# A change to a kernel

A Trainium2 kernel in raw Bass. Each change is traced through the code before it is run; then its result is given, and at the end why.

## The inputs

From the reference program:

~~~python
D_MODEL = 1024
BATCH = 1
SEQ = 256
DEPTH = 2
N_A = DEPTH // 2
N_B = DEPTH - N_A
CHUNK = 64
LEFT_CHUNKS = 8
BAND = (LEFT_CHUNKS + 1) * CHUNK
PAD = LEFT_CHUNKS * CHUNK
D_RNN = D_MODEL
LRU_BLOCKS = 8
LRU_BW = D_RNN // LRU_BLOCKS
CONV_W = 4
LRU_C = 8.0
N_HEADS = 16
HEAD_DIM = D_MODEL // N_HEADS
MAX_REL = 2 * CHUNK
MIN_REL = -(CHUNK - 1)
NREL = MAX_REL - MIN_REL + 1
D_FF = 4 * D_MODEL
EPS = 1e-6
DEPTH_2 = 1
MOBA_HEADS = 8
MOBA_HEAD_DIM = 64
MOBA_BLOCK = 256
MOBA_TOPK = 3
MOBA_QCHUNK = 64
SWA_Q_HEADS = 8
SWA_KV_HEADS = 2
SWA_HEAD_DIM = 64
SWA_WINDOW = 128
SWA_BLOCK = 128
MEM_HEADS = 4
MEM_HEAD_DIM = 128
MEM_LEN = 256
NUM_BUCKETS = 32
MAX_EXACT = NUM_BUCKETS // 2
REL_MAX_DISTANCE = 128
N_SELF_HEADS = MOBA_HEADS + SWA_Q_HEADS
FFN_HIDDEN = 2816
CONV_WIDTH = 3
RMS_EPS = 1e-6
MOBA_W = MOBA_HEADS * MOBA_HEAD_DIM
SWA_QW = SWA_Q_HEADS * SWA_HEAD_DIM
SWA_KVW = SWA_KV_HEADS * SWA_HEAD_DIM
MEM_W = MEM_HEADS * MEM_HEAD_DIM
_drawn_inputs = setup_inputs
def setup_inputs(seed=0):
    out = dict(first_inputs(seed))
    for name, value in second_inputs(seed + 1).items():
        if name != "x":
            out[name + "_2"] = value
    return out
def setup_inputs(seed=0):
    import zlib
    import numpy as np
    out = dict(_drawn_inputs(seed))
    spreads = {}
    factors = {'a_b_gate': 8.0,
     'kv_norm': 3.765,
     'k_norm': 8.0,
     'b_norm': 8.0,
     'b_q_norm': 8.0,
     'b_rel_bias': 6.947,
     'norm_ffn_post_2': 7.733,
     'norm_mem_2': 8.0,
     'swa_sinks_2': 33.808,
     'ffn_conv_b_2': 4.705,
     'norm_mix_post_2': 4.293,
     'rel_bias_2': 8.0,
     'w_branch_moba_2': 3.237,
     'w_branch_swa_2': 3.695}
    for name, (base, spread) in spreads.items():
        noise = np.random.default_rng([zlib.crc32(name.encode()), seed]).standard_normal(out[name].shape)
        drawn = base * np.exp(spread * noise) if base else spread * noise
        out[name] = __import__('jax').numpy.asarray(drawn.astype(out[name].dtype))
    for name, factor in factors.items():
        out[name] = (out[name] * factor).astype(out[name].dtype)
    return out
~~~

## The kernel

This version passes the check below. Parts that the changes do not touch are left out, as marked.

~~~python
from contextlib import ExitStack
import numpy as np
import concourse.bass as bass
from concourse import mybir
F32 = mybir.dt.float32
F32R = mybir.dt.float32r
ALU = mybir.AluOpType
ACT = mybir.ActivationFunctionType
AX_X = mybir.AxisListType.X
P = 128
T = 256
TT = T // P
# ... lines 13 to 18 left out
NREL = 192
MASKED = -1.0e30
LRU_C = 8.0
SLOTS = 4
LEAD = 3
UNIT = 2048
U_REC, U_GATE, U_LRU = [0, 1, 3, 5], [2, 4, 6, 8], 7
U_MEMK, U_MEMV, U_ROUT = 9, 11, 13
U_MLP0 = 17
U_K, U_Q, U_V, U_O = 49, 53, 57, 61
# ... lines 29 to 38 left out
G_REC, G_GATE, G_MEMK = [0, 2, 6, 10], [4, 8, 12, 14], 16
# ... lines 40 to 44 left out
def steps_of_units():
    n = []
    for u in range(N_UNITS):
        if u == U_LRU:
# ... lines 49 to 57 left out
            n.append(4 if any(v <= u < v + 2 for v in U_BR) else 2)
        elif u >= U_FFN:
            v = u - U_FFN
            n.append(2 if v < 2 or (v < N_UNITS - U_FFN - 1 and (v - 2) % 3 < 2) else 1)
        else:
            n.append(1)
# ... lines 64 to 73 stand in the diff
SQ_POST = [6, 8]
ROOTS = [2 * i for i in range(9)]
KO = [0, 4, 1, 5, 2, 6, 3, 7]
def bank_of(g):
    if g in [f + i for f in (G_REC[0], G_MLP0, G_MLP1, G_QMB, G_FFN) for i in range(2)]:
# ... lines 79 to 89 left out
def bass_blocks(nc, A, out):
# ... lines 91 to 95 left out
    a_in = A["a_w_in"][0]
    w_in2 = A["w_in_2"][0]
    w_kv = A["w_kv"]
    w_mem = A["w_mem_kv_2"][0]
# ... lines 100 to 102 left out
    w_units += [A["a_w_gate"][0].rearrange("k p n -> p k n"), gate_[3]]
    w_units += [cols(w_mem, KT, 256 * i) for i in range(2)]
    w_units += [rows(w_mem, 512 * i, 4, 512, 512) for i in range(2)]
    w_units += [rows(A["a_w_out"][0], 256 * i) for i in range(4)]
    def mlp_units(layer):
        up = [cols(A["w_up"][layer], KT, 256 * i) for i in range(16)]
        down = [rows(A["w_down"][layer], 256 * i) for i in range(16)]
# ... lines 110 to 115 left out
    w_units += [rows(A["b_w_q"][0], 256 * i) for i in range(4)]
    w_units += [rows(w_kv, 256 * i, 2, D, D) for i in range(4)]
    w_units += [rows(A["b_w_o"][0], 256 * i) for i in range(4)]
# ... lines 119 to 125 left out
    branch = lambda name: [rows(A[name][0], 0, 4, 512 * i, 512) for i in range(2)]
    w_units += gates2(0) + gates2(1) + branch("w_branch_moba_2") + gates2(2)
    w_units += branch("w_branch_swa_2") + branch("w_branch_mem_2")
    w_units += [rows(A["w_out_2"][0], 256 * i) for i in range(4)]
    up2, down2 = A["w_ffn_up_2"][0], A["w_ffn_down_2"][0]
# ... lines 131 to 137 left out
    with ctx:
        def sb(name, shape, dt=F32):
            return ctx.enter_context(nc.sbuf_tensor(name, shape, dt))
        def sem(name):
            return ctx.enter_context(nc.semaphore(name))
        bias_rows = nc.dram_tensor("bias_rows", [32, 384], F32, kind="Internal").ap()
        raw = sb("raw", [P, SLOTS, UNIT])
        whi = sb("whi", [P, SLOTS, UNIT], F32R)
        wlo = sb("wlo", [P, SLOTS, UNIT], F32R)
        res = sb("res", [P, TT, D])
        XA = sb("XA", [P, KT, 2, T], F32R)
# ... lines 149 to 156 left out
        sinks = sb("sinks", [P, 8])
# ... lines 158 to 170 left out
        PS = ctx.enter_context(nc.psum_tensor("PS", [P, 8, 512], F32))
        def area(o, n):
            return arena[:, o:o + n]
        S = [2048 * i for i in range(5)]
# ... lines 175 to 179 left out
        gate = area(S[2], 2048).rearrange("p (k n) -> p k n", k=8)
# ... lines 181 to 208 left out
        erow = area(S[2], 768).rearrange("p (k n) -> p k n", k=2)
        onehot = area(S[3], 384)
        relb = area(S[3] + 512, 16)
        s_landed = [sem(f"landed{i}") for i in range(SLOTS)]
        s_hi = sem("split_hi")
        s_lo = sem("split_lo")
        s_step = sem("pe_steps")
        s_evac = sem("group_evac")
# ... lines 217 to 220 left out
        s_ms, s_rms = sem("meansq_kq"), sem("rootmeansq_kq")
        s_xn, s_xnT = sem("xn_ready"), sem("xn_transposed")
        s_xhi, s_xlo = sem("x_hi"), sem("x_lo")
        s_chain = sem("dve_chain")
        s_achain = sem("act_chain")
# ... lines 226 to 232 stand in the diff
        s_e1, s_eps, s_e2 = sem("rel_rows"), sem("rel_psum"), sem("rel_rows2")
        s_ew = sem("bias_rows_written")
        s_b1l, s_b1 = sem("bias1_loaded"), sem("bias1_masked")
        s_b2l, s_b2 = sem("bias2_loaded"), sem("bias2_masked")
        s_sp0, s_sp1, s_spz, s_cc = sem("softplus_in"), sem("softplus_in2"), sem("softplus_exp"), sem("decay_scale")
# ... lines 238 to 240 left out
        s_a, s_q, s_sq, s_scan, s_gelu, s_y, s_yh, s_yl = (
# ... lines 242 to 263 left out
        def mlp_base(layer):
            return (U_MLP0, G_MLP0, 0) if layer == 0 else (U_MLP1, G_MLP1, 16)
        def out_of(H):
            return H // 2 if H < 32 else 16 + (H - 32)
        def ends_out(H):
# ... lines 269 to 275 stand in the diff
            return PS[:, b:b + 2, P * (k % 4):P * (k % 4) + P]
        def place_of(H):
            if H < 32:
                return prob3[:, H % 3, :], probT3[:, H % 2, :], H % 3
            return prob_me[:, H % 2, :], probT_me[:, H % 2, :], H % 3
        def score_bank(H):
            return 2 + H % 2
        def pt_bank(H):
            return 0 if H < 16 else 4 + H % 2
# ... lines 285 to 290 stand in the diff
        small_loads = []
        def small(dst, src):
            small_loads.append(lambda queue, done=s_small: queue.dma_start(dst, src).then_inc(done, 16))
        def vec(name, row, n):
            src = A[name].rearrange("a n -> (a n)") if len(A[name].shape) == 2 else A[name]
            small(rows_in[row:row + n, 0, :], src.rearrange("(k n) -> k n", n=P))
# ... lines 297 to 304 left out
        small(rows_in[R_CW:R_CW + 32, 0, :], A["a_conv_w"][0].rearrange("w (k n) -> (w k) n", n=P))
        vec("a_lambda", R_LAM, 8)
        small(rows_in[R_BG:R_BG + 16, 0, :], A["a_b_gate"][0].rearrange("b (k n) -> (b k) n", n=P))
        fw = A["ffn_conv_w_2"][0].rearrange("w (k n) -> (w k) n", n=P)
        small(rows_in[0:88, 1, :], fw[0:88])
        small(rows_in[0:44, 2, :], fw[88:132])
        small(rows_in[44:88, 2, :], A["ffn_conv_b_2"][0].rearrange("(k n) -> k n", n=P))
        for r, name in enumerate(("k_norm", "b_q_norm")):
            src = A[name] if r == 0 else A[name][0]
            for half_ in range(2):
                small(rows_in[r:r + 1, 3, 64 * half_:64 * half_ + 64], src.rearrange("(a n) -> a n", a=1))
        @block.sync
        def _(sp):
            sp.dma_start(res[:], A["x"][0].rearrange("(t p) n -> p t n", p=P)).then_inc(s_x, 16)
            def load(u, slot, value):
                if value is not None:
                    sp.wait_ge(s_lo, value)
                dst = raw[:, slot, :].rearrange("p (k n) -> p k n", k=w_units[u].shape[1])
                if u in U_SWQ:
                    for h in range(2):
                        sp.dma_start(dst[:, :, P * h:P * h + P], w_units[u][:, :, h, :]).then_inc(s_landed[slot], 16)
                    return
                sp.dma_start(dst, w_units[u]).then_inc(s_landed[slot], 16)
# ... lines 328 to 334 stand in the diff
                    sp.dma_start(xn, A["mem_2"][0].rearrange("(t p) n -> p t n", p=P)).then_inc(s_mem, 16)
            for t in range(TT):
                sp.wait_ge(s_add, 4 * A_FFN + 2 * t + 2)
                sp.dma_start(out[0, P * t:P * t + P, :], res[:, t, :]).then_inc(s_out, 16)
            sp.wait_ge(s_out, 16 * TT)
        @block.gpsimd
        def _(pool):
            pool.memset(ident[:], 0.0).then_inc(s_ident, 1)
            pool.wait_ge(s_ident, 1)
# ... lines 344 to 354 stand in the diff
                chain[0] += 1
                ins.then_inc(s_pchain, 1)
                pool.wait_ge(s_pchain, chain[0])
            def roots(b):
                for t in range(TT):
                    pool.wait_ge(s_ss, 4 * b + 2 * t + 2)
                    link(pool.tensor_scalar(ss[:, 4 + t:5 + t], ss[:, 2 * t:2 * t + 1], ss[:, 2 * t + 1:2 * t + 2], EPS,
                                            ALU.add, ALU.add))
                    pool.tensor_tensor(rstd[:, t:t + 1], ss[:, 4 + t:5 + t], mhalf[:, 0:1], ALU.pow).then_inc(s_rstd, 1)
            def toeplitz(dst, row0, heads):
# ... lines 365 to 370 stand in the diff
            link(pool.tensor_scalar(cneg[:], sp_a[:], 2.0 / (2 * TERMS + 1), 2.0 / (2 * TERMS - 1), ALU.mult, ALU.add))
            for n in range(TERMS - 2, -1, -1):
                link(pool.tensor_tensor(cneg[:], cneg[:], sp_a[:], ALU.mult))
                link(pool.tensor_scalar(cneg[:], cneg[:], 1.0, 2.0 / (2 * n + 1), ALU.mult, ALU.add))
            link(pool.tensor_tensor(cneg[:], cneg[:], sp_b[:], ALU.mult))
# ... lines 376 to 379 left out
            pool.dma_start(bias_rows[0:16, :], erow[0:16, 0, :]).then_inc(s_ew, 16)
            pool.wait_ge(s_e2, 1)
            pool.dma_start(bias_rows[16:32, :], erow[0:16, 1, :]).then_inc(s_ew, 16)
            for k in range(KT):
# ... lines 384 to 386 left out
                pool.tensor_tensor(XB[:, k, 1, :], xc[:, k, :], XB[:, k, 0, :].bitcast(F32), ALU.subtract)\
# ... lines 388 to 390 left out
                v = ig[:, 4 * h:4 * h + 4, :]
                pool.tensor_tensor(v, v, xc[:, 4 * h:4 * h + 4, :], ALU.mult).then_inc(s_ix, 1)
            pool.wait_ge(s_ew, 32)
            roots(SQ_NORM[2])
            toeplitz(bias1, 0, 16).then_inc(s_b1l, 16)
# ... lines 396 to 401 stand in the diff
            pool.wait_ge(s_b2l, 16)
            pool.affine_select(out=bias1[:, :, 0:P], in_=bias1[:, :, 0:P], compare_op=ALU.is_ge, fill=MASKED,
                               base=1 - P, pattern=[[0, 16], [1, P]], channel_multiplier=1).then_inc(s_b2, 1)
            pool.affine_select(out=bias1[:, 8:16, P:T], in_=bias1[:, 8:16, P:T], compare_op=ALU.is_ge, fill=MASKED,
                               base=P - 2, pattern=[[0, 8], [-1, P]], channel_multiplier=-1).then_inc(s_b2, 1)
            roots(SQ_NORM[5])
            for b in (1, 2):
                if b == 2:
                    pool.wait_ge(s_pv, 36)
                    for i, name in enumerate(("norm_mix_post_2", "norm_ffn_post_2")):
                        pool.dma_start(gpost[:, i, :], A[name][0].partition_broadcast(P)).then_inc(s_gp, 16)
                for k in range(8):
                    g = G_BR[b] + k
                    pool.wait_ge(s_evac, g + 1)
# ... lines 416 to 420 left out
        def _(act):
# ... lines 422 to 426 left out
            def split(u, it=0, units=0, steps=0):
                if u is None or u >= N_UNITS:
                    return
                s = u % SLOTS
                act.wait_ge(s_landed[s], it * (16 * units // SLOTS) + LANDED(u))
                if u >= SLOTS:
                    act.wait_ge(s_step, it * steps + AFTER[u - SLOTS])
                if u in U_SWQ:
                    act.activation(swq(whi, s, 0)[0], swq(raw, s, 0)[1], ACT.Copy)
                    act.activation(swq(whi, s, 1)[0], swq(raw, s, 1)[1], ACT.Copy).then_inc(s_hi, 1)
                    return
                act.activation(whi[:, s, :], raw[:, s, :], ACT.Copy).then_inc(s_hi, 1)
            def evac(g, step, dst, func=ACT.Copy, scale=1.0):
                act.wait_ge(s_step, step)
                act.activation(dst, PS[:, bank_of(g), 0:T], func, scale=scale).then_inc(s_evac, 1)
            def unit_a(u, g, dsts, func=ACT.Copy, scale=1.0):
                split(u + LEAD)
                for m, dst in enumerate(dsts):
                    evac(g + m, BEFORE(u) + m + 1, dst, func, scale)
            def unit_b(u):
                split(u + LEAD)
            def squares(b, src, ready):
                for i, (t, c, bank) in enumerate(pieces()):
                    ready(i)
                    v = PS[:, bank, :] if src is None else src[:, t, 512 * c:512 * c + 512]
                    junk = xn[:, t, 512 * c:512 * c + 512] if src is None else PS[:, bank, :]
# ... lines 453 to 457 left out
            def norm(n, src, outs, ready, bank=0):
                squares(SQ_NORM[n], src, ready)
                norm_hi(n, outs, bank)
            def norm_hi(n, outs, bank=0):
# ... lines 462 to 464 left out
                i = 0
                for X, row in outs:
                    for k in KO:
                        if i >= 2:
                            act.wait_ge(s_xlo, NORM_HI[n] + i - 1)
# ... lines 470 to 476 stand in the diff
            norm_hi(0, [(XA, R_ANORM)])
            split(1)
            split(2)
            act.wait_ge(s_sp0, 1)
            act.activation(sp_b[:], sp_a[:], ACT.Exp, scale=-1.0).then_inc(s_spz, 1)
            def rec_unit(i):
                u, g = U_REC[i], G_REC[i]
                split(u + LEAD)
                for m, k in enumerate((2 * i, 2 * i + 1)):
                    act.wait_ge(s_step, BEFORE(u) + m + 1)
                    v = PS[:, bank_of(g + m), 0:T]
                    act.activation(xrec[:, k, 3:3 + T], v, ACT.Copy)
                    act.activation(xc[:, k, :], v, ACT.Identity, scale=vecs[:, R_CW + 24 + k:R_CW + 25 + k],
                                   bias=vecs[:, R_CB + k:R_CB + k + 1]).then_inc(s_evac, 1)
# ... lines 491 to 494 left out
            def gate_unit(i):
                unit_a(U_GATE[i], G_GATE[i], [gate[:, 2 * i + m, :] for m in range(2)], ACT.Gelu_apprx_tanh)
# ... lines 497 to 501 left out
            conv_hi(1)
            rec_unit(2)
            gate_unit(1)
            conv_hi(2)
            squares(SQ_NORM[1], xn, lambda i: act.wait_ge(s_mem, 16))
# ... lines 507 to 515 stand in the diff
                ins.then_inc(s_lru, 1)
            split(U_GATE[3] + LEAD)
            act.wait_ge(s_lru, 8)
            act.wait_ge(s_cc, 1)
            def decays(h):
                for n in range(4 * h, 4 * h + 4):
                    act.activation(av[:, n, :], rg[:, n, :], ACT.Exp, scale=cneg[:, n:n + 1]).then_inc(s_a, 1)
                for n in range(4 * h, 4 * h + 4):
                    act.activation(rg[:, n, :], rg[:, n, :], ACT.Tanh, scale=cpos[:, n:n + 1]).then_inc(s_a, 1)
            decays(0)
            norm_hi(1, [(XB, R_MEM)], bank=4)
            decays(1)
# ... lines 528 to 535 stand in the diff
            for k in range(2):
                act.wait_ge(s_y, k + 1)
                act.activation(XA[:, 4 * k:4 * k + 4, 0, :], xc[:, 4 * k:4 * k + 4, :], ACT.Copy).then_inc(s_yh, 1)
            unit_b(U_MEMV + 1)
            for i in range(4):
                unit_b(U_ROUT + i)
            def mlp(layer):
                u0, g0, _ = mlp_base(layer)
                st0 = BEFORE(u0)
                def hid(j, it=0):
                    act.wait_ge(s_evac, it * 4 + g0 + 2 * j + 2)
                    act.activation(XB[:, 2 * (j % 2):2 * (j % 2) + 2, 0, :], up[:, j % 2], ACT.Copy).then_inc(s_hh, 1)
                def relu(g, dst, step, it=0):
                    act.wait_ge(s_step, it * 6 + step)
                    act.activation(dst, PS[:, bank_of(g), 0:T], ACT.Relu).then_inc(s_relu, 1)
# ... lines 551 to 569 left out
            for i in range(4):
                unit_b(U_K + i)
# ... lines 572 to 583 left out
            unit_b(U_Q)
            kq_square(0)
            unit_b(U_Q + 1)
            kq_root(0)
            unit_b(U_Q + 2)
            kq_evac(0)
            unit_b(U_Q + 3)
            unit_b(U_V)
            kq_square(1)
            unit_b(U_V + 1)
            kq_root(1)
            unit_b(U_V + 2)
            kq_evac(1)
            unit_b(U_V + 3)
            def values_out():
                act.wait_ge(s_step, AFTER[U_V + 3])
# ... lines 600 to 603 left out
            def exps(H):
# ... lines 605 to 616 left out
                if 24 <= H < 32:
                    ins = act.activation(ssink[:, r, :], snmax[:, r, :], ACT.Exp, bias=sinks[:, H - 24:H - 23])
# ... lines 619 to 625 left out
            def attn_hi(H):
# ... lines 627 to 631 left out
                if o >= 8:
                    if (o - 8) % 4 == 0 and o >= 16:
                        act.wait_ge(s_step, AFTER[U_BR[0] + 1])
                act.activation(X[:, k, 0, :], PS[:, out_bank(H), 0:T], ACT.Copy).then_inc(s_ohi, 1)
            exps(0)
            exps(1)
            values_out()
# ... lines 639 to 649 stand in the diff
            mlp(1)
            norm(5, res, [(XA, R_MIX)], added(A_MLP1))
            two = lambda v, i: [v[:, 2 * i + m, :] for m in range(2)]
            for i in range(2):
                unit_a(U_QKV + i, G_QMB + 2 * i, two(qT_mb, i), scale=0.125)
            for i in range(2):
                unit_a(U_QKV + 2 + i, G_KMB + 2 * i, two(kT_mb, i))
            for i in range(2):
                unit_b(U_QKV + 4 + i)
            for i in range(2):
                unit_a(U_QKV + 6 + i, G_QSW + 2 * i, two(qT_sw, i), scale=0.125)
            unit_a(U_QKV + 8, G_KSW, [kT_sw])
            for i in range(2):
                unit_a(U_QKV + 9 + i, G_QME + 2 * i, two(qT_me, i), scale=float(P) ** -0.5)
            def gates(b, k, H, last):
# ... lines 665 to 668 left out
                evac(G_G2[b] + k, BEFORE(U_G2[b]) + k + 1, g_br[b][:, k, :], ACT.Tanh, 0.5)
# ... lines 670 to 683 left out
            act.wait_ge(s_evac, G_G2[2])
# ... lines 685 to 693 left out
            for i in range(4):
                unit_b(U_OUT2 + i)
            def product(i_product, u_last):
                return lambda i: act.wait_ge(*((s_tok, 3 * i_product + i + 1) if i < 3 else (s_step, AFTER[u_last])))
            squares(SQ_POST[0], None, product(A_OUT2, U_OUT2 + 3))
            norm(6, res, [(XA, R_FFN)], added(A_OUT2))
            def ffn_evac(u, g0, e, j):
                for m in range(2):
                    f, c = 2 * e + m, e * 22 + 2 * j + m
                    act.wait_ge(s_step, BEFORE(u) + m + 1)
                    v = PS[:, bank_of(g0 + m), 0:T]
                    act.activation(fu[:, f, 2:2 + T], v, ACT.Copy)
                    act.activation(fc[:, f, :], v, ACT.Identity, scale=fvec[:, 1, c:c + 1],
                                   bias=fvec[:, 1, 44 + c:45 + c]).then_inc(s_evac, 1)
            for j in range(FFN_STEPS):
# ... lines 709 to 715 left out
                act.activation(fc[:, 0:2, :], fc[:, 0:2, :], ACT.Gelu_apprx_tanh).then_inc(s_gelu2, 1)
# ... lines 717 to 723 left out
        def _(pe):
            def group(g, slot, m, view, ktiles, X, it=0, groups=0, k0=0, xready=None):
                if g >= ring_of(g):
                    pe.wait_ge(s_evac, it * groups + g - ring_of(g) + 1)
                hi, lo = view(whi, slot), view(wlo, slot)
                for i, k in enumerate(KO if ktiles == KT else range(ktiles)):
                    if xready is not None:
                        pe.wait_ge(s_xlo, xready + i + 1)
# ... lines 732 to 735 left out
                ins.then_inc(s_step, 1)
            def have(u, it=0, units=0):
                pe.wait_ge(s_lo, it * units + u + 1)
            def unit_a(u, g, X=XA, xready=None):
                have(u)
                for m in range(2):
                    group(g + m, u % SLOTS, m, W8, KT, X, xready=xready if m == 0 else None)
            def tokens(slot, view, ktiles, X, k0, bank, n, first, last, c0=0, width=512, pieces_=False):
                hi, lo = view(whi, slot), view(wlo, slot)
# ... lines 745 to 748 left out
                if last and pieces_:
# ... lines 750 to 756 left out
                    ins.then_inc(s_step, 1)
# ... lines 758 to 764 left out
                ins.then_inc(s_step, 1)
            def layer_b(u, X, bank=4, pieces_=True, ready=None):
                for i in range(4):
# ... lines 768 to 770 left out
                    tokens((u + i) % SLOTS, W2, 2, X, 2 * i, bank, 2, i == 0, i == 3, pieces_=pieces_)
            def norm_T(n, bank=0):
                for t in range(TT):
                    pe.wait_ge(s_xn, 2 * n + t + 1)
                    for k in range(KT):
                        ins = pe.transpose(PS[:, bank + t + 2 * (k // 4), P * (k % 4):P * (k % 4) + P],
                                           xn[:, t, P * k:P * k + P], ident[:])
# ... lines 778 to 791 stand in the diff
                unit_a(U_REC[2 + i], G_REC[2 + i])
            unit_a(U_GATE[2], G_GATE[2])
            have(U_LRU)
# ... lines 795 to 800 stand in the diff
                    w, wl = W8(whi, s)[:, n, P * e:P * e + P], W8(wlo, s)[:, n, P * e:P * e + P]
                    dst = PS[:, 4 + n % 4, T * e:T * e + T]
                    pe.matmul(dst, w, XB[:, n, 0, :], start=(e == 0), stop=False, skip_group_check=True)
# ... lines 804 to 810 stand in the diff
                unit_a(U_MEMK + i, G_MEMK + 2 * i, X=XB, xready=NORM_HI[1] if i == 0 else None)
            for i in range(2):
                have(U_MEMV + i)
                if i == 0:
                    pe.wait_ge(s_evac, G_MEMK + 2)
                tokens((U_MEMV + i) % SLOTS, W4, 4, XB, 4 * i, 0, 1, i == 0, i == 1)
            layer_b(U_ROUT, XA, ready=lambda i: pe.wait_ge(s_yl, i // 2 + 1))
            def mlp(layer):
                u0, g0, p0 = mlp_base(layer)
                unit_a(u0, g0, xready=NORM_HI[2 if layer == 0 else 4])
                def down(i, j, first=False, last=False, it=0):
                    have(u0 + 2 + 2 * i if not last else u0 + MLP_UNITS - 1, it, 4)
                    pe.wait_ge(s_hl, it * 2 + p0 + j + 1)
                    s = (u0 + 2 + 2 * i if not last else u0 + MLP_UNITS - 1) % SLOTS
                    tokens(s, W2, 2, XB, 2 * (j % 2), 4, 2, first, last, pieces_=True)
                def up_(i, it=0):
                    u = u0 + 1 + 2 * i
                    have(u, it, 4)
                    for m in range(2):
                        group(g0 + 2 * i + 2 + m, u % SLOTS, m, W8, KT, XA, it, 4)
# ... lines 831 to 845 left out
            layer_b(U_K, XA, pieces_=False, ready=lambda i: pe.wait_ge(s_xlo, NORM_HI[3] + (3, 7, 8, 8)[i]))
            pe.wait_ge(s_xlo, NORM_HI[3] + 16)
# ... lines 848 to 858 left out
            for i in range(3):
                have(U_V + i)
                tokens((U_V + i) % SLOTS, W2, 2, XA, 2 * i, 4, 2, i == 0, False)
            kq_T(1)
            have(U_V + 3)
            def score(H):
                bank = score_bank(H)
                if H in (32, 33):
                    pe.wait_ge(s_evac, G_BR[0] + H - 25)
# ... lines 868 to 915 left out
            def part(u, i, k, t, X, opens=False):
                hi, lo = W2(whi, u % SLOTS), W2(wlo, u % SLOTS)
# ... lines 918 to 923 left out
            for k in range(2):
                for t in range(TT):
                    ins = part(U_V + 3, 3, k, t, XA)
# ... lines 927 to 930 left out
            ins.then_inc(s_step, 1)
            for H in range(16):
                if H + 2 < 16:
                    score(H + 2)
                if H >= 4:
                    i, k, t = (H - 4) // 4, (H - 4) // 2 % 2, H % 2
                    if t == 0:
                        have(U_O + i)
                        pe.wait_ge(s_olo, 2 * i + k + 1)
                    ins = part(U_O + i, i, k, t, XB, opens=i == 0 and k == 0)
                    if k and t:
                        ins.then_inc(s_step, 1)
# ... lines 943 to 948 left out
            have(U_O + 3)
            pe.wait_ge(s_olo, 8)
            tokens((U_O + 3) % SLOTS, W2, 2, XB, 6, 4, 2, False, True, pieces_=True)
# ... lines 952 to 954 left out
            for i in range(2):
                unit_a(U_QKV + i, G_QMB + 2 * i, xready=NORM_HI[5] if i == 0 else None)
            for i in range(2):
                unit_a(U_QKV + 2 + i, G_KMB + 2 * i)
            for i in range(2):
                have(U_QKV + 4 + i)
                tokens((U_QKV + 4 + i) % SLOTS, W4, 4, XA, 4 * i, 6, 1, i == 0, i == 1)
            for i in range(2):
                unit_a(U_QKV + 6 + i, G_QSW + 2 * i)
            u = U_QKV + 8
            have(u)
            group(G_KSW, u % SLOTS, 0, W8, KT, XA)
            hi, lo = W8(whi, u % SLOTS), W8(wlo, u % SLOTS)
# ... lines 968 to 973 left out
            ins.then_inc(s_step, 1)
            for i in range(2):
                unit_a(U_QKV + 9 + i, G_QME + 2 * i)
            pe.wait_ge(s_evac, G_QME + 4)
            pe.wait_ge(s_bev, B_VSW + 1)
            def gates(b, k, H, last):
# ... lines 980 to 983 left out
                group(G_G2[b] + k, u % SLOTS, k % 2, W8, KT, XA)
# ... lines 985 to 988 left out
            def branch(b, k):
# ... lines 990 to 993 left out
                group(G_BR[b] + k, u % SLOTS, k % 4, W4, 4, XB, k0=4 * (b % 2))
# ... lines 995 to 1014 left out
            def up2_(j):
                u = U_FFN if j == 0 else U_FFN + 2 + 3 * (j - 1)
                unit_a(u, G_FFN + 4 * j, xready=NORM_HI[6] if j == 0 else None)
                unit_a(u + 1, G_FFN + 4 * j + 2)
            def down2(j):
# ... lines 1020 to 1022 left out
                tokens(u % SLOTS, W2, 2, XB, 2 * (j % 2), 4, 2, j == 0, j == FFN_STEPS - 1, pieces_=True)
# ... lines 1024 to 1029 left out
        def _(dve):
            chain = [0]
            def link(ins):
                chain[0] += 1
                ins.then_inc(s_chain, 1)
                dve.wait_ge(s_chain, chain[0])
            def split(u, it=0, units=0):
                if u is None or u >= N_UNITS:
# ... lines 1038 to 1043 stand in the diff
                                                ALU.subtract)
                    ins.then_inc(s_lo, 1)
                    return
                dve.tensor_tensor(wlo[:, s, :], raw[:, s, :], whi[:, s, :].bitcast(F32), ALU.subtract).then_inc(s_lo, 1)
            def norm(n, src, outs, late=None, bank=0):
                for t in range(TT):
                    dve.wait_ge(s_rstd, ROOTS[SQ_NORM[n]] + t + 1)
                    dve.tensor_scalar(xn[:, t, :], src[:, t, :], rstd[:, t:t + 1], None, ALU.mult).then_inc(s_xn, 1)
                if outs:
                    norm_lo(n, outs, bank, late)
            def norm_lo(n, outs, bank=0, late=None):
                i = NORM_HI[n]
                for o, (X, row) in enumerate(outs):
                    if o == 1:
                        split(late)
                    for k in KO:
# ... lines 1060 to 1062 left out
                        dve.scalar_tensor_tensor(lo, xnT(bank, k), vecs[:, row + k:row + k + 1], hi.bitcast(F32),
                                                 ALU.mult, ALU.subtract).then_inc(s_xlo, 1)
                if late is not None and len(outs) == 1:
                    split(late)
            def add_out(product, u_last):
                for i, (t, c, bank) in enumerate(pieces()):
                    dve.wait_ge(*((s_tok, 3 * product + i + 1) if i < 3 else (s_step, AFTER[u_last])))
# ... lines 1070 to 1082 left out
            dve.tensor_tensor(sp_a[:], lam, sp_c[:], ALU.max).then_inc(s_sp0, 1)
            link(dve.tensor_scalar(sp_c[:], sp_c[:], 0.0, None, ALU.max))
            split(1)
            split(2)
            dve.wait_ge(s_spz, 1)
# ... lines 1088 to 1094 stand in the diff
            dve.wait_ge(s_eps, 1)
            dve.tensor_copy(erow[0:16, 1, :], PS[0:16, 7, 0:384]).then_inc(s_e2, 1)
            def conv(i):
                dve.wait_ge(s_evac, G_REC[i] + 2)
                for w in range(3):
                    for k in (2 * i, 2 * i + 1):
# ... lines 1101 to 1107 left out
            split(U_REC[0] + LEAD)
            conv(0)
            split(U_REC[1] + LEAD)
            conv(1)
            for i in range(2):
                split(U_GATE[i] + LEAD)
                split(U_REC[2 + i] + LEAD)
                conv(2 + i)
            norm(1, xn, [])
            split(U_GATE[2] + LEAD)
            split(U_LRU + LEAD)
            split(U_GATE[3] + LEAD)
# ... lines 1120 to 1129 left out
                dve.wait_ge(s_ix, h + 1)
                link(dve.tensor_tensor(half(ig, h), half(ig, h), half(rg, h), ALU.mult))
                for k in range(4 * h, 4 * h + 4):
                    ins = dve.tensor_tensor_scan(rg[:, k, :], av[:, k, :], ig[:, k, :], 0.0, ALU.mult, ALU.add)
                link(ins)
# ... lines 1135 to 1141 stand in the diff
                dve.wait_ge(s_yh, k + 1)
                dve.tensor_tensor(XA[:, 4 * k:4 * k + 4, 1, :], xc[:, 4 * k:4 * k + 4, :],
                                  XA[:, 4 * k:4 * k + 4, 0, :].bitcast(F32), ALU.subtract).then_inc(s_yl, 1)
            split(U_MEMV + 1 + LEAD)
            dve.wait_ge(s_step, AFTER[U_MEMV + 1])
# ... lines 1147 to 1150 left out
            def mlp(layer):
                u0, g0, p0 = mlp_base(layer)
                def relu2(g, dst, it=0):
                    dve.wait_ge(s_relu, it * 4 + 2 * p0 + g - g0 + 1)
                    dve.scalar_tensor_tensor(dst, PS[:, bank_of(g), 0:T], 0.0, dst, ALU.max, ALU.mult).then_inc(s_evac, 1)
                def hid_lo(j, it=0):
                    dve.wait_ge(s_hh, it * 2 + p0 + j + 1)
                    k = 2 * (j % 2)
                    dve.tensor_tensor(XB[:, k:k + 2, 1, :], up[:, j % 2], XB[:, k:k + 2, 0, :].bitcast(F32),
                                      ALU.subtract).then_inc(s_hl, 1)
# ... lines 1161 to 1180 left out
            def kq_out(r, u_last, bank):
                dve.wait_ge(s_step, AFTER[u_last])
# ... lines 1183 to 1196 left out
            split(U_Q + LEAD)
            kq_out(0, U_K + 3, 4)
            kq_norm(0)
            for i in range(1, 4):
                split(U_Q + i + LEAD)
# ... lines 1202 to 1208 stand in the diff
                bank = score_bank(H)
                dve.wait_ge(s_S, H + 1)
                if H < 32:
                    if H >= 3:
                        dve.wait_ge(s_pt, H - 2)
# ... lines 1214 to 1224 left out
                if 24 <= H < 32:
                    link(dve.tensor_scalar(smax[:, r, :], smax[:, r, :], sinks[:, H - 24:H - 23], None, ALU.max))
# ... lines 1227 to 1236 left out
            def attn_lo(H):
# ... lines 1238 to 1242 left out
                dve.tensor_tensor(X[:, k, 1, :], PS[:, out_bank(H), 0:T], X[:, k, 0, :].bitcast(F32), ALU.subtract)\
                   .then_inc(s_olo, 1)
            dve.wait_ge(s_b1, 1)
            row_max(0)
            row_max(1)
            for H in range(16):
# ... lines 1249 to 1256 stand in the diff
            add_out(A_O, U_O + 3)
            norm(4, res, [(XA, R_MLP + 8)], late=U_O + 3 + LEAD)
            mlp(1)
            norm(5, res, [(XA, R_MIX)], late=U_MLP1 + MLP_UNITS - 1 + LEAD)
            for i in range(6):
                split(U_QKV + i + LEAD)
            dve.wait_ge(s_step, AFTER[U_QKV + 5])
# ... lines 1264 to 1266 left out
            dve.wait_ge(s_step, AFTER[U_QKV + 8])
# ... lines 1268 to 1280 left out
            def branch(b, k):
                g = G_BR[b] + k
                dve.wait_ge(s_step, BEFORE(U_BR[b]) + k + 1)
                dve.wait_ge(s_evac, g)
                if 8 * b + k >= 12:
                    dve.wait_ge(s_sum, 8 * b + k - 11)
                dst = merged[:, k, :] if b == 0 else ubr[:, g % 4, :]
                dve.scalar_tensor_tensor(dst, g_br[b][:, k, :], 1.0, PS[:, bank_of(g), 0:T], ALU.add, ALU.mult)\
                   .then_inc(s_evac, 1)
# ... lines 1290 to 1304 left out
            def merged_lo(k):
                dve.wait_ge(s_mh, k + 1)
                dve.scalar_tensor_tensor(XA[:, 4 * k:4 * k + 4, 1, :], merged[:, 4 * k:4 * k + 4, :], 0.5,
                                         XA[:, 4 * k:4 * k + 4, 0, :].bitcast(F32), ALU.mult, ALU.subtract)\
# ... lines 1309 to 1333 left out
            def conv2(g0, e, j):
                dve.wait_ge(s_evac, g0 + 2)
# ... lines 1336 to 1343 left out
            for j in range(FFN_STEPS):
# ... lines 1345 to 1353 left out
                dve.tensor_tensor(XB[:, k:k + 2, 1, :], fc[:, 0:2, :], XB[:, k:k + 2, 0, :].bitcast(F32),
                                  ALU.subtract).then_inc(s_fl, 1)
# ... lines 1356 to 1358 left out
def bucket_onehot():
# ... lines 1360 to 1364 left out
_INS = ['x', 'a_norm', 'a_w_in', 'a_conv_w', 'a_conv_b', 'a_w_gate', 'a_b_gate', 'a_lambda', 'a_w_out', 'kv_norm',
        'w_kv', 'k_norm', 'b_norm', 'b_w_q', 'b_q_norm', 'b_rel_bias', 'b_w_o', 'mlp_norm', 'w_up', 'w_down', 'mem_2',
        'norm_mix_pre_2', 'norm_mix_post_2', 'norm_ffn_pre_2', 'norm_ffn_post_2', 'norm_mem_2', 'w_in_2', 'rel_bias_2',
        'swa_sinks_2', 'w_mem_kv_2', 'w_branch_moba_2', 'w_branch_swa_2', 'w_branch_mem_2', 'w_out_2', 'w_ffn_up_2',
        'ffn_conv_w_2', 'ffn_conv_b_2', 'w_ffn_down_2']
def kernel(**inputs):
# ... lines 1371 to 1375 left out
    arrays, A = {}, {}
    for name in _INS + ['bucket_onehot']:
        a = bucket_onehot() if name == 'bucket_onehot' else _np.asarray(inputs[name])
        a = _np.ascontiguousarray(a)
        arrays[f"in_{name}"] = a
        A[name] = nc.dram_tensor(f"in_{name}", a.shape, _mybir.dt.from_np(a.dtype), kind="ExternalInput").ap()
    out = nc.dram_tensor("out_0", (1, 256, 1024), _mybir.dt.float32, kind="ExternalOutput").ap()
    bass_blocks(nc, A, out)
    r = _run(nc, [arrays], core_ids=[0])
    return r.results[0]["out_0"]
~~~

## The check

Each version is built for the chip and then run in the instruction-level simulator with its race detector on. The run must end, and the outputs must be finite and agree with the reference within bounds. A version can fail by a data race, a semaphore race, a deadlock, NaN or inf, wrong values, a read of memory that it has not written, or a refusal by the build. The simulator fills memory that was never written with NaN and refuses most reads of bytes that still belong to an earlier tile. The race detector takes semaphore waits and drains, with what follows from them, as order. Queue order serves between TensorE's matmuls and transposes, except in the row-tile case below; on another engine it does not order a compute instruction's write after an earlier compute instruction's read, whatever the distance. It also counts as data races, when nothing orders them, two engines on one PSUM bank and 32-partition quadrant, reads included; two matmuls from different row tiles of one tiling mode into one bank and quadrant; and two Pool instructions in which different Q7 cores both read or both write the same 16 partitions, the cores being counted from each operand's start partition. A wait on an engine's compute instruction covers its earlier compute instructions. Most reads of SBUF or PSUM bytes last written under another tensor's name are refused, padding included.

## Change 1, to the kernel above

~~~diff
--- before.py
+++ after.py
@@ -64,10 +64,11 @@
     return n
 STEPS = steps_of_units()
 AFTER = [sum(STEPS[:u + 1]) for u in range(N_UNITS)]
+AFTER[U_LRU] = AFTER[U_GATE[3]]
 def LANDED(u):
     return 16 * (u // SLOTS + 1) + 16 * sum(v <= u and v % SLOTS == u % SLOTS for v in U_SWQ)
 def BEFORE(u):
-    return AFTER[u - 1] if u else 0
+    return sum(STEPS[:u])
 B_MEMV, B_K, B_Q, B_V, B_VMB, B_VSW = range(6)
 A_ROUT, A_MLP0, A_O, A_MLP1, A_OUT2, A_FFN = range(6)
 SQ_NORM = [0, 1, 2, 3, 4, 5, 7]
@@ -226,7 +227,7 @@
         s_pchain = sem("pool_chain")
         s_const = sem("constants")
         s_ident = sem("identity")
-        s_small, s_tables = sem("small_loads"), sem("pool_loads")
+        s_small, s_small2, s_tables = sem("small_loads"), sem("small_loads_pool"), sem("bias_table_loads")
         s_x = sem("x_loaded")
         s_mem = sem("mem_loaded")
         s_vT, s_vec = sem("vectors_transposed"), sem("vectors_ready")
@@ -269,7 +270,7 @@
             return H >= 32 or H % 2 == 1
         def attn_dst(o):
             return (XB, o) if o < 8 else (XB, (o - 8) % 8)
-        N_SMALL = (11, 11)
+        BY_POOL, BY_SP, BY_ACT = 5, 7, 6
         ubr = area(S[2], 1024).rearrange("p (b n) -> p b n", b=4)
         def xnT(bank, k):
             b = bank + 2 * (k // 4)
@@ -285,6 +286,7 @@
         def out_bank(H):
             return 1 if H < 16 else 6 + out_of(H) % 2
         SPLIT_AT = {1: U_O, 8: U_O + 1, 12: U_O + 2}
+        POOL_SPLIT = [u + LEAD for u in (U_V + 3, U_O, U_O + 1, U_O + 2)]
         def pieces(bank0=4):
             return [(t, c, bank0 + 2 * t + c) for t in range(TT) for c in range(2)]
         NORM_HI = [8 * n + (8 if n > 3 else 0) for n in range(8)]
@@ -328,7 +330,7 @@
             for u in range(N_UNITS):
                 load(u, u % SLOTS, u - SLOTS + 1 if u >= SLOTS else None)
                 if u == 0:
-                    for load_small in small_loads[7:14]:
+                    for load_small in small_loads[BY_POOL:BY_POOL + BY_SP]:
                         load_small(sp)
                 if u == 3:
                     sp.wait_ge(s_xnT, 1)
@@ -344,11 +346,8 @@
             pool.affine_select(out=ident[:], in_=ident[:], compare_op=ALU.not_equal, fill=1.0, base=0,
                                pattern=[[-1, P]], channel_multiplier=1).then_inc(s_ident, 1)
             pool.memset(mhalf[:], -0.5).then_inc(s_const, 1)
-            for load_small in small_loads[:7]:
-                load_small(pool, s_tables)
-            for dst, src in ((erow[0:16, 0, 65:65 + NREL], A["b_rel_bias"][0]), (relb[0:32, :], A["rel_bias_2"]),
-                             (onehot[0:32, :], A["bucket_onehot"]), (sinks[:], A["swa_sinks_2"][0].partition_broadcast(P))):
-                pool.dma_start(dst, src).then_inc(s_tables, 16)
+            for load_small in small_loads[:BY_POOL]:
+                load_small(pool, s_small2)
             pool.wait_ge(s_const, 1)
             chain = [0]
             def link(ins):
@@ -365,6 +364,10 @@
                 src = bass.AP(bias_rows.tensor, row0 * 384 + 1, [[1, P], [384, heads], [1, T]])
                 return pool.dma_start(dst, src)
             roots(SQ_NORM[0])
+            TABLES = ((erow[0:16, 0, 65:65 + NREL], A["b_rel_bias"][0]), (relb[0:32, :], A["rel_bias_2"]),
+                      (onehot[0:32, :], A["bucket_onehot"]), (sinks[:], A["swa_sinks_2"][0].partition_broadcast(P)))
+            for dst, src in TABLES:
+                pool.dma_start(dst, src).then_inc(s_tables, 16)
             pool.wait_ge(s_sp1, 1)
             link(pool.tensor_tensor(sp_a[:], sp_b[:], sp_b[:], ALU.mult))
             TERMS = 9
@@ -396,6 +399,11 @@
             pool.wait_ge(s_b1l, 16)
             pool.memset(bias1[0:CHUNK, :, 0:CHUNK], MASKED).then_inc(s_b1, 1)
             roots(SQ_NORM[3])
+            for u in POOL_SPLIT:
+                pool.wait_ge(s_lo, u)
+                pool.wait_ge(s_hi, u + 1)
+                pool.tensor_tensor(wlo[:, u % SLOTS, :], raw[:, u % SLOTS, :], whi[:, u % SLOTS, :].bitcast(F32),
+                                   ALU.subtract).then_inc(s_lo, 1)
             pool.wait_ge(s_Sfree, 16)
             toeplitz(bias1, 16, 16).then_inc(s_b2l, 16)
             roots(SQ_NORM[4])
@@ -470,7 +478,7 @@
                         act.activation(X[:, k, 0, :].rearrange("p (t n) -> p t n", t=TT), xnT(bank, k), ACT.Copy,
                                        scale=vecs[:, row + k:row + k + 1]).then_inc(s_xhi, 1)
                         i += 1
-            for load_small in small_loads[14:]:
+            for load_small in small_loads[BY_POOL + BY_SP:]:
                 load_small(act)
             squares(SQ_NORM[0], res, lambda i: act.wait_ge(s_x, 16))
             split(0)
@@ -507,9 +515,12 @@
             rec_unit(3)
             gate_unit(2)
             conv_hi(3)
-            split(U_LRU + LEAD)
             for n in range(8):
-                act.wait_ge(s_step, BEFORE(U_LRU) + n + 1)
+                if n == 4:
+                    split(U_LRU + LEAD)
+                    for m in range(2):
+                        evac(G_GATE[3] + m, BEFORE(U_LRU) + 5 + m, gate[:, 6 + m, :])
+                act.wait_ge(s_step, BEFORE(U_LRU) + n + (1 if n < 4 else 3))
                 for e, dst in enumerate((rg, ig)):
                     ins = act.activation(dst[:, n, :], PS[:, 4 + n % 4, T * e:T * e + T], ACT.Sigmoid,
                                          bias=vecs[:, R_BG + 2 * n + e:R_BG + 2 * n + e + 1])
@@ -528,8 +539,7 @@
             for h in range(2):
                 act.wait_ge(s_q, h + 1)
                 act.activation(rg[:, 4 * h:4 * h + 4, :], rg[:, 4 * h:4 * h + 4, :], ACT.Sqrt).then_inc(s_sq, 1)
-            for m in range(2):
-                evac(G_GATE[3] + m, BEFORE(U_GATE[3]) + m + 1, gate[:, 6 + m, :], ACT.Gelu_apprx_tanh)
+            act.activation(gate[:, 6:8, :], gate[:, 6:8, :], ACT.Gelu_apprx_tanh).then_inc(s_gelu, 1)
             for i in range(2):
                 unit_a(U_MEMK + i, G_MEMK + 2 * i, [kT_me[:, 2 * i + m, :] for m in range(2)])
             unit_b(U_MEMV)
@@ -639,11 +649,11 @@
             for H in range(16):
                 if H + 2 < 16:
                     exps(H + 2)
-                if H in SPLIT_AT:
-                    unit_b(SPLIT_AT[H])
                 probs_out(H)
                 if H:
                     attn_hi(H - 1)
+                if H in SPLIT_AT:
+                    unit_b(SPLIT_AT[H])
             attn_hi(15)
             unit_b(U_O + 3)
             norm(4, res, [(XA, R_MLP + 8)], added(A_O))
@@ -778,14 +788,15 @@
                 ins.then_inc(s_xnT, 1)
             pe.wait_ge(s_ident, 2)
             norm_T(0)
-            pe.wait_ge(s_small, 16 * N_SMALL[0])
-            pe.wait_ge(s_tables, 16 * N_SMALL[1])
+            pe.wait_ge(s_small, 16 * (BY_SP + BY_ACT))
+            pe.wait_ge(s_small2, 16 * BY_POOL)
             pe.transpose(PS[:, 6, 0:P], rows_in[:, 0, :], ident[:])
             for r in range(2):
                 pe.transpose(PS[:, 6, P + 88 * r:P + 88 * r + 88], rows_in[0:88, 1 + r, :], ident[0:88, 0:88])
             pe.transpose(PS[:, 6, 384:386], rows_in[0:2, 3, :], ident[0:2, 0:2]).then_inc(s_vT, 1)
+            unit_a(U_REC[0], G_REC[0], xready=NORM_HI[0])
+            pe.wait_ge(s_tables, 16 * 4)
             pe.matmul(PS[0:16, 7, 0:384], relb[0:32, :], onehot[0:32, :], start=True, stop=True).then_inc(s_eps, 1)
-            unit_a(U_REC[0], G_REC[0], xready=NORM_HI[0])
             unit_a(U_REC[1], G_REC[1])
             for i in range(2):
                 unit_a(U_GATE[i], G_GATE[i])
@@ -795,6 +806,8 @@
             s = U_LRU % SLOTS
             for n in range(8):
                 pe.wait_ge(s_cl, n + 1)
+                if n == 4:
+                    unit_a(U_GATE[3], G_GATE[3])
                 if n >= 4:
                     pe.wait_ge(s_lru, n - 3)
                 for e in range(2):
@@ -804,7 +817,6 @@
                     pe.matmul(dst, w, XB[:, n, 1, :], start=False, stop=False, skip_group_check=True)
                     ins = pe.matmul(dst, wl, XB[:, n, 0, :], start=False, stop=(e == 1), skip_group_check=True)
                 ins.then_inc(s_step, 1)
-            unit_a(U_GATE[3], G_GATE[3])
             pe.wait_ge(s_lru, 8)
             norm_T(1, bank=4)
             for i in range(2):
@@ -1038,6 +1050,8 @@
                     return
                 s = u % SLOTS
                 dve.wait_ge(s_hi, it * units + u + 1)
+                if u - 1 in POOL_SPLIT:
+                    dve.wait_ge(s_lo, u)
                 if u in U_SWQ:
                     for j in range(2):
                         ins = dve.tensor_tensor(swq(wlo, s, j)[0], swq(raw, s, j)[1], swq(whi, s, j)[0].bitcast(F32),
@@ -1088,7 +1102,7 @@
             link(dve.tensor_scalar(sp_a[:], sp_b[:], 2.0, None, ALU.add))
             link(dve.reciprocal(sp_a[:], sp_a[:]))
             dve.tensor_tensor(sp_b[:], sp_b[:], sp_a[:], ALU.mult).then_inc(s_sp1, 1)
-            dve.wait_ge(s_tables, 16 * N_SMALL[1])
+            dve.wait_ge(s_tables, 16 * 4)
             dve.tensor_copy(erow[0:16, 0, 0:65], erow[0:16, 0, 65:66].to_broadcast([16, 65])).then_inc(s_e1, 1)
             dve.tensor_copy(erow[0:16, 0, 65 + NREL:384],
                             erow[0:16, 0, 64 + NREL:65 + NREL].to_broadcast([16, 384 - 65 - NREL])).then_inc(s_e1, 1)
@@ -1135,7 +1149,7 @@
             for i in range(2):
                 split(U_MEMK + i + LEAD)
             for h in range(2):
-                dve.wait_ge(s_evac, G_GATE[1 + 2 * h] + 2)
+                dve.wait_ge(*((s_evac, G_GATE[1] + 2) if h == 0 else (s_gelu, 1)))
                 dve.tensor_tensor(half(xc, h), half(rg, h), half(gate, h), ALU.mult).then_inc(s_y, 1)
             split(U_MEMV + LEAD)
             for k in range(2):
@@ -1202,7 +1216,7 @@
             split(U_V + LEAD)
             kq_out(1, U_Q + 3, 0)
             kq_norm(1)
-            for i in range(1, 4):
+            for i in range(1, 3):
                 split(U_V + i + LEAD)
             def row_max(H):
                 pr, _, r = place_of(H)
@@ -1249,8 +1263,6 @@
                 norm_probs(H)
                 if H + 2 < 16:
                     row_max(H + 2)
-                if H in SPLIT_AT:
-                    split(SPLIT_AT[H] + LEAD)
                 if H:
                     attn_lo(H - 1)
             attn_lo(15)
~~~

### Trace

1. The diff, hunk by hunk.
 - AFTER[U_LRU] takes AFTER[U_GATE[3]]; BEFORE sums STEPS.
 - Semaphore s_small2 is added; s_tables narrows to four table loads.
 - N_SMALL becomes BY_POOL, BY_SP, BY_ACT = 5, 7, 6.
 - POOL_SPLIT = units 63, 64, 65, 66.
 - SP, Pool and Act slices of small_loads change; Pool's table DMAs move behind roots(SQ_NORM[0]).
 - Pool writes wlo for POOL_SPLIT and increments s_lo.
 - Act puts split(10) and the two GATE[3] evacuations at n == 4, as Copy; one Gelu over gate[:, 6:8] increments s_gelu.
 - Act's split in the H loop moves behind attn_hi.
 - PE changes its waits, puts the bias matmul (bank 7) after unit_a(U_REC[0]), and puts unit_a(U_GATE[3]) inside the LRU loop.
 - DVE drops splits 63 to 66, waits on s_lo in split(67), waits for 64 on s_tables, and waits on s_gelu.

2. Step counts. U_LRU = 7 and U_GATE[3] = 8. With B = BEFORE(7), PE posts B+1 to B+4 for n = 0..3, then B+5 and B+6 for groups 14 and 15, then B+7 to B+10. Act waits for B+n+1 when n < 4, B+5 and B+6 in the evacuations, and B+n+3 for n = 4..7, which is B+7 to B+10. All match. BEFORE stops using AFTER[7]: `return sum(STEPS[:u])` does that. Split(11) reuses slot 3 and waits for AFTER[7], now B+10, so LRU reads of slot 3 are finished.

3. Can the LRU loop deadlock? At n = 4 PE needs s_cl 5, s_lo 9 and s_evac for the ring. DVE's split(8) belongs to U_REC[3]+LEAD, before this. Act has evacuated groups 0 to 13 before its loop. PE then needs s_lru 1, which Act's n = 0 supplies. Act's split(10) needs raw slot 2 loaded (SP waits for s_lo 7) and AFTER[6]. DVE sits in split(10) until Act reaches n = 4, but Act's n = 0..3 needs only PE, whose s_cl follows the convolutions already run. No cycle.

4. Which banks do groups 14 and 15 take? bank_of is left out. LRU uses `PS[:, 4 + n % 4, ...]`. If ordinary groups also used banks 4 to 7 in a ring of eight, group 12 would sit in bank 4 with no evacuation wait before LRU n = 0; the printed lines have only have(U_LRU) and s_cl. This points to a ring in banks 0 to 3, giving banks 2 and 3, behind evacuations 11 and 12.

5. Is the in-place Gelu ordered behind its Copies? The Copies precede the sigmoids n = 4..7 in Act's queue, and Act later runs `act.wait_ge(s_lru, 8)`. Only all eight sigmoid pairs can meet that, and a wait on an engine's compute instruction covers its earlier compute instructions. DVE's half 1 reads gate 4..7; s_gelu 1 follows the evacuations of 4 and 5 too. Half 0 keeps s_evac 10. s_gelu is already in the semaphore tuple; any use in left-out lines is not visible.

6. s_evac stays in group order: 15 and 16 come after 14, MEMK begins at 17. Nothing is skipped.

7. Small loads. Before: 7 on Pool plus 4 tables = 11, and SP 7 plus Act 4 = 11, so 18 small loads. Now 5 + 7 + 6 = 18. s_small reaches 16*13 and s_small2 16*5; both waits are for full totals, so no partial DMA count can satisfy them. load_small(pool, s_small2) passes the second argument that the lambda accepts. The tables give 64 and both readers wait for 64. Pool's DMA of erow follows the rel_rows work that DVE does after that wait; sinks are ordered through the same wait.

8. Moving the bias matmul. PE needs XA and bank space first. DVE reaches s_eps after splits 1 and 2 and the softplus; Act supplies s_spz before rec_unit(0). PE reaches the matmul after groups 0 and 1, which need only s_lo 1 and s_xlo. No cycle appears with Pool's later table DMAs: roots(0) needs the squares and s_const only.
 Bank 7 is then read by DVE. If groups 0 and 1 used bank 7, the earlier order would have written it without waiting for s_e2, so banks 4 and 5 are the consistent reading. LRU n = 3 on bank 7 follows s_cl, hence conv, hence DVE's copy.

9. Do onehot and relb in S[3] still survive? Earlier they were read before any REC step; now Act may run rec_unit(0), writing xrec and xc, while PE reads onehot. Placement of xrec, xc, rg and ig is in left-out lines. If xc lay in S[3] this would race. rg and ig are first written after LRU steps, behind the matmul, so they are harmless there. The printed lines cannot show an overlap. For erow, gate shares S[2]; the s_ew condition guarding it is not printed, and neither the s_ew increments nor the gate(0) write is altered.

10. Pool splits. DVE's last are 60, 61, 62, giving s_lo 63. Pool waits for s_lo 63 and s_hi 64, writes slot 3, s_lo 64; then 64 (slot 0) gives 65, 65 (slot 1) gives 66, 66 (slot 2) gives 67. DVE's next is late = 61+3+3 = 67; u-1 = 66 is in the list, so it waits for s_lo 67 and then makes 68. Increments from two engines are therefore strictly ordered, and every threshold has one meaning.
 WAR on wlo: Act's split waits for AFTER[u-4] before s_hi, so PE has finished the old slot. raw has landed by Act's s_landed wait. SP overwrites raw slot 3 for unit 67 only at s_lo 64, after Pool's read. Both operands are SBUF, start at partition 0 and are legal on Pool; no core crosses another's partitions.

11. Liveness of those splits. PE needs have(63), s_lo 64, at H = 12; Act's s_hi 64 comes from unit_b(U_V+3). have(64) needs 65, and s_hi 65 arrives at Act H = 1. Act's split(65) at H = 8 waits for AFTER[61], posted by PE at H = 7 before the PV work that attn_hi(7) already needed. Split(66) at H = 12 takes PE's H = 11 step. Split(67) follows H = 15. Pool is detained until Act H = 12; its next duties are s_Sfree 16 with bias2 and roots(4), wanted only after the H loop. bias1's mask was set before. No cycle.

12. Weighing. No fault is established. The riskiest new access is Pool's wlo write between DVE splits, closed by `pool.wait_ge(s_hi, u + 1)` and by DVE's `dve.wait_ge(s_lo, u)`. What remains open is the unseen placement around S[3] in step 9. The forecast is that the version passes; if it does not, a data race is the likeliest failure.

Verdict before the run: it passes the check (chance of passing: 77 in 100).

### Result

The version passed the check.

## Why change 1 passed

A near version failed with a data race:

~~~text
RaceCondition: Single-core race (core 0)
WRITE(wlo) without proper synchronization with prior op WRITE(wlo) which is DVE instruction #237, but this WRITE is only synchronized with DVE instructions through #236.
Prior Instruction I-8078 : DVE TensorTensor wait:S[split_hi]>=64 out=[dt.float32r@wlo_set+6144:[[8192, 128], [1, 2048]]] in=[dt.float32@raw_set+6144:[[8192, 128], [1, 2048]], dt.float32@whi_set+6144:[[8192, 128], [1, 2048]]] op=AluOpType.subtract  update:S[split_lo]++1
[cut]
~~~

From that version to this one (the hunks that bear on the fault; 8 others are left out):

~~~diff
--- before.py
+++ after.py
@@ -1215,5 +1217,5 @@
             kq_out(1, U_Q + 3, 0)
             kq_norm(1)
-            for i in range(1, 4):
+            for i in range(1, 3):
                 split(U_V + i + LEAD)
             def row_max(H):
~~~

The easiest place to break is the handover of the low split from DVE to Pool and back. `POOL_SPLIT` is 63, 64, 65, 66, so DVE must stop at unit 62. `for i in range(1, 3)` does that: `split(U_V + i + LEAD)` gives 61 and 62, and s_lo stands at 63. Pool's `pool.wait_ge(s_lo, u)` with u = 63 then covers every earlier DVE write of wlo. Pool takes s_lo to 67, and `dve.wait_ge(s_lo, u)` holds DVE's split of 67 until then.

The near version kept `range(1, 4)`. DVE also split unit 63: the message shows `wait:S[split_hi]>=64` and wlo at +6144, which is slot 3 (3 x 2048), exactly unit 63. Pool, likely the unnamed writer, writes the same slot after s_lo 63 only. That covers DVE through #236 (unit 62), not #237. The deciding rule comes from the check: between compute instructions of DVE and Pool, order must follow from semaphore waits and drains, and none joined these two writes.

By the code, the double split would also add one extra increment. s_lo could reach 65 before unit 64 is split. SP's load of unit 68 waits for just 65, so it could overwrite raw slot 0 early. That is harm on a chip too (not run). Eight other hunks differ as well; they are not printed here, and the message names only wlo.

The trace in hindsight. The forecast was right. Step 10 decided it: DVE's last splits are "60, 61, 62, giving s_lo 63", then Pool's 64 to 67 and DVE's 68; the recount agrees, and step 11's liveness holds. Step 4 (ring in banks 0 to 3) and step 8 (groups 0 and 1 in banks 4 and 5) rested on the left-out `bank_of`; step 9 left open where xc and xrec lie beside onehot and relb, and step 7 leaned on left-out erow lines. The pass settles these for the simulator: no race was reported there. It proves none of the guessed bank numbers and says nothing of the chip.

To carry over. When units of a counted stream move from one engine to another, list the units each engine handles and check that every unit is handled exactly once, and that at both handovers each engine's waits, with what follows from them, cover the other's last increment.
